# A change to a kernel

A Trainium2 kernel in Tile. Each change is traced through the code before it is run; then its result is given, and at the end why.

## The inputs

From the reference program:

~~~python
D_MODEL = 2048
BATCH = 1
SEQ = 256
DEPTH = 1
GRID_W = 64
HEAD_DIM = 128
N_Q_HEADS = 16
N_KV_HEADS = 4
Q_BLOCK = 128
ROPE_THETA = 10000.0
ROPE_AXIS_DIM = HEAD_DIM // 2
HGRN_HEADS = D_MODEL // 128
HGRN_EXPAND = 128
HGRN_HEAD_V = D_MODEL // HGRN_HEADS
HGRN_CHUNK = 64
D_FF = 4 * D_MODEL
PLE_DIM = 256
EPS = 1e-6
ATTN_Q = N_Q_HEADS * HEAD_DIM
ATTN_KV = N_KV_HEADS * HEAD_DIM
HGRN_K = HGRN_HEADS * HGRN_EXPAND
HGRN_V = HGRN_HEADS * HGRN_HEAD_V
IN_SPLITS = (ATTN_Q, ATTN_KV, ATTN_KV, HGRN_K, HGRN_K, HGRN_K, HGRN_V, HGRN_V, D_MODEL, D_MODEL)
D_IN = ATTN_Q + 2 * ATTN_KV + 3 * HGRN_K + 2 * HGRN_V + 2 * D_MODEL
kernel_name = "hybrid_gqa_axialrope_hgrn2_bidir_gated_merge"
_drawn_inputs = setup_inputs
def setup_inputs(seed: int = 0) -> dict:
    key = jax.random.key(seed)
    ks = jax.random.split(key, 20)
    f32 = jnp.float32
    nrm = lambda k, shape, scale: jax.random.normal(k, shape, f32) * scale
    gain = lambda k, shape: 1.0 + 0.05 * jax.random.normal(k, shape, f32)
    return {
        "x": jax.random.normal(ks[0], (BATCH, SEQ, D_MODEL), f32),
        "p": jax.random.normal(ks[1], (DEPTH, BATCH, SEQ, PLE_DIM), f32),
        "g_mix": gain(ks[2], (DEPTH, D_MODEL)),
        "w_in": nrm(ks[3], (DEPTH, D_MODEL, D_IN), D_MODEL ** -0.5),
        "g_q": gain(ks[4], (DEPTH, HEAD_DIM)),
        "g_k": gain(ks[5], (DEPTH, HEAD_DIM)),
        "w_o_attn": nrm(ks[6], (DEPTH, ATTN_Q, D_MODEL), ATTN_Q ** -0.5),
        "hgrn_lb": nrm(ks[7], (DEPTH + 1, 2, HGRN_K), 0.5),
        "g_hgrn": gain(ks[8], (DEPTH, HGRN_HEAD_V)),
        "w_o_hgrn": nrm(ks[9], (DEPTH, HGRN_V, D_MODEL), HGRN_V ** -0.5),
        "w_out": nrm(ks[10], (DEPTH, D_MODEL, D_MODEL), D_MODEL ** -0.5),
        "g_mlp": gain(ks[11], (DEPTH, D_MODEL)),
        "w_up": nrm(ks[12], (DEPTH, D_MODEL, D_FF), D_MODEL ** -0.5),
        "w_down": nrm(ks[13], (DEPTH, D_FF, D_MODEL), D_FF ** -0.5),
        "g_ple": gain(ks[14], (DEPTH, D_MODEL)),
        "w_ple_gate": nrm(ks[15], (DEPTH, D_MODEL, D_MODEL), D_MODEL ** -0.5),
        "w_ple": nrm(ks[16], (DEPTH, PLE_DIM, D_MODEL), PLE_DIM ** -0.5),
        "g_final": gain(ks[17], (D_MODEL,)),
    }
def setup_inputs(seed=0):
    import zlib
    import numpy as np
    out = dict(_drawn_inputs(seed))
    spreads = {}
    factors = {'g_q': 8.0, 'g_k': 8.0, 'hgrn_lb': 3.826, 'g_hgrn': 3.318, 'g_ple': 26.018}
    for name, (base, spread) in spreads.items():
        noise = np.random.default_rng([zlib.crc32(name.encode()), seed]).standard_normal(out[name].shape)
        drawn = base * np.exp(spread * noise) if base else spread * noise
        out[name] = __import__('jax').numpy.asarray(drawn.astype(out[name].dtype))
    for name, factor in factors.items():
        out[name] = (out[name] * factor).astype(out[name].dtype)
    return out
~~~

## The kernel

This version passes the check below.

~~~python
import numpy as np
import concourse.bass as bass
from concourse import mybir
F32 = mybir.dt.float32
F32R = mybir.dt.float32r
U8 = mybir.dt.uint8
AF = mybir.ActivationFunctionType
ALU = mybir.AluOpType
AX = mybir.AxisListType
PSUM = bass.MemoryType.PSUM
P = 128
D = 2048
S = 256
KT = D // P
NT = S // P
HD = 128
EPS = 1e-6
GROUPS = ["k", "v", "q0", "q1", "q2", "q3"] + [f"{c}{j}" for c in "igab" for j in range(4)]
LEVELS = (1, 2, 4, 8, 16, 32, 64)
LOAD_AHEAD = 2
PREP_AHEAD = 1
def build(tc, xT, xtok, pT, gains, gfin_in, ropet, ident_in, masks_in, ghg_in, lb_in,
          w_mov, w_st, w_oa, w_oh, w_out, w_up, w_dn, w_pg, w_ple, out):
    nc = tc.nc
    act, dve, pool, pe, sp = nc.scalar, nc.vector, nc.gpsimd, nc.tensor, nc.sync
    def view(t, off, dims):
        return bass.AP(t.tensor, t.offset + off, [list(t.ap[0])] + [list(d) for d in dims])
    MLP = ("u0", "u1", "d0", "u2", "d1", "u3", "d2", "d3")
    order = []
    def plan(arr, n, j):
        order.extend((arr, j, c) for c in range(n))
    for g in GROUPS[:6]:
        plan("in", 4, GROUPS.index(g))
    for j in range(4):
        for g in "ig":
            plan("in", 4, GROUPS.index(f"{g}{j}"))
        for h in range(4 * j, 4 * j + 4):
            order.extend(("st", 3 * h + a) for a in range(3))
    for j in range(4):
        plan("in", 4, GROUPS.index(f"a{j}"))
        plan("oa", 4, j)
        plan("in", 4, GROUPS.index(f"b{j}"))
        plan("oh", 4, j)
    for j in range(4):
        plan("out", 4, j)
    for step in MLP:
        c = int(step[1])
        if step[0] == "u":
            order.extend(("up", 16 * c + f) for f in range(16))
        else:
            for j in range(4):
                plan("dn", 4, 4 * c + j)
    order += [("ple", 0), ("ple", 1)]
    for j in range(4):
        plan("pg", 4, j)
    aps = {"in": w_mov, "st": w_st, "oa": w_oa, "oh": w_oh, "out": w_out, "up": w_up, "dn": w_dn, "pg": w_pg,
           "ple": w_ple}
    import contextlib
    with contextlib.ExitStack() as es:
        def open_pool(name, bufs=1, **kw):
            st = contextlib.ExitStack()
            p = st.enter_context(tc.tile_pool(name=name, bufs=bufs, **kw))
            return p, st
        cst, st_ = open_pool("cst"); es.enter_context(st_)
        wraw, st_ = open_pool("wraw"); es.enter_context(st_)
        com, st_ = open_pool("com"); es.enter_context(st_)
        big, st_ = open_pool("big", 6); es.enter_context(st_)
        psg, st_ = open_pool("psg", 4, space=PSUM); es.enter_context(st_)
        psm, st_ = open_pool("psm", 4, space=PSUM); es.enter_context(st_)
        cnt = [0]
        def nm(s):
            cnt[0] += 1
            return f"{s}_{cnt[0]}"
        def bigt(dt, shape):
            return big.tile(shape, dt, tag="big", name=nm("big"))
        def gps():
            return psg.tile([P, 512], F32, tag="g", name=nm("g"))
        def mps():
            return psm.tile([P, 512], F32, tag="m", name=nm("m"))
        raws, preps = {}, {}
        pos = [0, 0, 0]
        def load(i):
            key = order[i]
            r = wraw.tile([P, 2048], F32, tag="raw", bufs=3, name=nm("raw"))
            src = aps[key[0]][key[1:]]
            sp.dma_start(r, src)
            raws[i] = r
        def prep_half(i, hf):
            sl = raws[i][:, hf * 1024:(hf + 1) * 1024]
            hi = wraw.tile([P, 1024], F32R, tag="hi", bufs=4, name=nm("hi"))
            lo = wraw.tile([P, 1024], F32R, tag="lo", bufs=4, name=nm("lo"))
            act.activation(hi, sl, AF.Copy)
            dve.tensor_tensor(lo, sl, hi, ALU.subtract)
            his, los = preps.setdefault(i, ([], []))
            his.append(hi)
            los.append(lo)
        def prep(i):
            for hf in range(2):
                with tc.high_priority(None if i < 24 else 0):
                    prep_half(i, hf)
            del raws[i]
        def next_w(key):
            i = pos[0]
            assert order[i] == key, (order[i], key)
            while pos[1] < min(len(order), i + 1 + LOAD_AHEAD):
                load(pos[1]); pos[1] += 1
            while pos[2] < min(len(order), i + 1 + PREP_AHEAD):
                prep(pos[2]); pos[2] += 1
            pos[0] += 1
            return preps.pop(i)
        clock = [0.0]
        last_mm = [None]
        woven = []
        def weave(gen):
            woven.append([gen, 0.0])
        def advance(entry):
            try:
                entry[1] = clock[0] + next(entry[0])
            except StopIteration:
                woven.remove(entry)
        def tick(us):
            clock[0] += us
            for entry in woven[:2]:
                if clock[0] >= entry[1]:
                    advance(entry)
                    break
        def flush():
            while woven:
                advance(min(woven, key=lambda en: en[1]))
        def wsl(w, k, n):
            per = 1024 // n
            t = w[k // per]
            o = (k % per) * n
            return t[:, o:o + n]
        def xs(X, k):
            return X[k // 8][:, k % 8]
        def gemm_st(key, X, last=None):
            his, los = next_w(key)
            ps = gps()
            for k in range(KT):
                if k == 12 and last:
                    last()
                x = xs(X, k)
                pe.matmul(ps, wsl(his, k, P), x, start=k == 0, stop=False)
                pe.matmul(ps[:, :S], wsl(los, k, P), x[:, 0, :], start=False, stop=k == KT - 1)
                tick(0.327)
            return ps
        def merge(ps, z):
            act.activation(z, ps[:, S:], AF.Copy)
            dve.tensor_tensor(z, ps[:, :S], z, ALU.add)
            return z
        def gemm_mov(arr, j, X, last=None, stagger=False):
            ps = [gps() for _ in range(NT)]
            def chunk(c, w, ts):
                for a, ws in ((0, w[0]), (1, w[0]), (0, w[1])):
                    for kk in range(4):
                        k = 4 * c + kk
                        for t in ts:
                            last_mm[0] = pe.matmul(ps[t], xs(X, k)[:, a, t * P:(t + 1) * P], wsl(ws, kk, 512),
                                                   start=k == 0 and a == 0 and ws is w[0],
                                                   stop=k == KT - 1 and ws is w[1])
                        tick(0.216 * len(ts))
            for c in range(2 if stagger else 4):
                if c == 3 and last:
                    last()
                chunk(c, next_w((arr, j, c)), range(NT))
            if stagger:
                if last:
                    last()
                ws = [next_w((arr, j, c)) for c in (2, 3)]
                for t in range(NT):
                    for c in (2, 3):
                        chunk(c, ws[c - 2], (t,))
            return ps
        def proj(g, X):
            return gemm_mov("in", GROUPS.index(g), X)
        def to_T(srcs, X, e0, gain=None):
            yield 2.5
            for e in (e0, e0 + 2):
                tp = mps()
                for a in range(2):
                    for t in range(NT):
                        o = (e - e0 + a) * P
                        pe.transpose(tp[:, a * S + t * P:a * S + (t + 1) * P], srcs[t][:, o:o + P], ident)
                if gain is None:
                    dst = X[e // 8][:, e % 8:e % 8 + 2]
                    tv = tp.rearrange("p (e t) -> p e t", e=2)
                    act.activation(dst[:, :, 0, :], tv, AF.Copy)
                    dve.tensor_tensor(dst[:, :, 1, :], tv, dst[:, :, 0, :], ALU.subtract)
                else:
                    for a in range(2):
                        dst, tv, g = xs(X, e + a), tp[:, a * S:(a + 1) * S], gain[:, e + a:e + a + 1]
                        act.activation(dst[:, 0, :], tv, AF.Copy, scale=g)
                        dve.scalar_tensor_tensor(dst[:, 1, :], tv, g, dst[:, 0, :], ALU.mult, ALU.subtract)
                yield 0.5
        def ctile(shape, dt=F32):
            n = nm("c")
            return cst.tile(shape, dt, tag=n, name=n)
        ph1, st1 = open_pool("ph1", side="right")
        def t1(shape, tag, bufs=1, dt=F32):
            return ph1.tile(shape, dt, tag=tag, bufs=bufs, name=nm(tag))
        gn = ctile([P, 4, KT])
        ident = ctile([P, P])
        nhalf = ctile([P, 8])
        masks = ctile([P, len(LEVELS), P], U8)
        ghg = ctile([P, HD])
        lbt = ctile([P, 2, 2, KT])
        rp = t1([P, 2, 2 * NT, HD], "qT")
        mkf = t1([P, len(LEVELS), P], "pt")
        xf = bigt(F32, [P, KT, S])
        xg = bigt(F32, [P, KT, S])
        Hx = [bigt(F32R, [P, 8, 2, S]) for _ in range(2)]
        Hm = []
        quarter = lambda X, qd: X[qd // 2][:, 4 * (qd % 2):4 * (qd % 2) + 4]
        def load_x(qd):
            sp.dma_start(xf[:, 4 * qd:4 * qd + 4], xT[:, 4 * qd:4 * qd + 4])
        def split(X, src, qd, part=slice(0, 4)):
            hq = quarter(X, qd)[:, part]
            act.activation(hq[:, :, 0, :], src, AF.Copy)
            dve.tensor_tensor(hq[:, :, 1, :], src, hq[:, :, 0, :], ALU.subtract)
        def scale_x(qd, eng):
            q4 = slice(4 * qd, 4 * qd + 4)
            eng.tensor_tensor(xg[:, q4], xf[:, q4], gn[:, 0, q4].unsqueeze(2).to_broadcast([P, 4, S]), ALU.mult)
            split(Hx, xg[:, q4], qd)
        dve.memset(nhalf, -0.5)
        sp.dma_start(gn, gains)
        raws[0] = wraw.tile([P, 2048], F32, tag="raw", bufs=3, name=nm("raw"))
        for a in range(2):
            k2, w2 = slice(2 * a, 2 * a + 2), slice(1024 * a, 1024 * a + 1024)
            sp.dma_start(xf[:, k2], xT[:, k2])
            sp.dma_start(raws[0][:, w2], w_mov[order[0][1:]][:, w2])
        load_x(1)
        load(1)
        load_x(2)
        load(2)
        load_x(3)
        pos[1] = 3
        for a in range(2):
            k2 = slice(2 * a, 2 * a + 2)
            dve.tensor_tensor(xg[:, k2], xf[:, k2], gn[:, 0, k2].unsqueeze(2).to_broadcast([P, 2, S]), ALU.mult)
            split(Hx, xg[:, k2], 0, k2)
            prep_half(0, a)
        scale_x(1, dve)
        scale_x(2, pool)
        prep(1)
        scale_x(3, pool)
        pos[2] = 2
        def rsq(outt, v, n):
            pool.tensor_tensor(outt, v, nhalf[:, :n], ALU.pow)
        def bcast_r(rt, R):
            ps = mps()
            for t in range(NT):
                pe.matmul(ps[:, t * P:(t + 1) * P], rt[:, t:t + 1].to_broadcast([P, P]), ident,
                          start=True, stop=True)
            dve.tensor_copy(R, ps[:, :S])
        rtok = ctile([P, NT])
        rtok_s = ctile([P, NT])
        xss = ctile([P, NT, 2])
        R0 = t1([P, S], "R0")
        ropeg = t1([P, 2, 2, NT, HD], "ropeg")
        lmx = ctile([P, 2, KT])
        lex = ctile([P, 2, 2, KT])
        lsum = ctile([P, 2, KT])
        low = ctile([P, 2, KT])
        oml = ctile([P, 2, KT])
        have_r = []
        def setup():
            for ap, src in ((ident, ident_in), (rp, ropet), (mkf, masks_in), (ghg, ghg_in), (lbt, lb_in)):
                sp.dma_start(ap, src)
            yield 12.0
            xt = bigt(F32, [P, NT, D])
            for t in range(NT):
                for a in range(2):
                    with tc.issue_after(last_mm[0].ins):
                        xh = xt[:, t, 1024 * a:1024 * a + 1024]
                        sp.dma_start(xh, xtok[t][:, 1024 * a:1024 * a + 1024])
                        act.activation(xh, xh, AF.Square, accum_out=xss[:, t, a:a + 1])
                    yield 2.6
            dve.tensor_tensor(rtok, xss[:, :, 0], xss[:, :, 1], ALU.add)
            dve.tensor_scalar(rtok, rtok, 1.0 / D, EPS, ALU.mult, ALU.add)
            rsq(rtok, rtok, NT)
            dve.tensor_scalar(rtok_s, rtok, HD ** -0.5, None, ALU.mult)
            for w in (1, 0):
                for t in range(NT):
                    for a in range(2):
                        pool.tensor_tensor(ropeg[:, w, a, t], rp[:, 0, NT * a + t], rp[:, 1, 2 * w + a], ALU.mult)
            have_r.append(True)
            yield 20.0
            with tc.issue_after(last_mm[0].ins):
                bcast_r(rtok, R0)
            dve.tensor_copy(masks, mkf)
            Hm.extend(bigt(F32R, [P, 8, 2, S]) for _ in range(2))
            for qd in range(4):
                xq = xg[:, 4 * qd:4 * qd + 4]
                pool.tensor_tensor(xq, xq, R0.unsqueeze(1).to_broadcast([P, 4, S]), ALU.mult)
                split(Hm, xq, qd)
                yield 3.0
            dve.tensor_tensor(lmx, lbt[:, 0], lbt[:, 1], ALU.max)
            dve.tensor_tensor(lex, lbt, lmx.unsqueeze(1).to_broadcast([P, 2, 2, KT]), ALU.subtract)
            act.activation(lex, lex, AF.Exp)
            dve.tensor_tensor(lsum, lex[:, 0], lex[:, 1], ALU.add)
            dve.reciprocal(lsum, lsum)
            dve.tensor_tensor(low, lex[:, 0], lsum, ALU.mult)
            dve.tensor_tensor(oml, lex[:, 1], lsum, ALU.mult)
        def heads_T(ps, w, tag, pause):
            zas = []
            for t in range(NT):
                ss = t1([P, 4], "ss", 2)
                scr = t1([P, HD], "scr", 2)
                for h in range(4):
                    act.activation(scr, ps[t][:, h * HD:(h + 1) * HD], AF.Square,
                                   scale=rtok_s[:, t:t + 1], accum_out=ss[:, h:h + 1])
                rs = t1([P, 4], "rs", 2)
                dve.tensor_scalar(rs, ss, EPS, None, ALU.add)
                rsq(rs, rs, 4)
                dve.tensor_scalar(rs, rs, rtok[:, t:t + 1], None, ALU.mult)
                zn = com.tile([P, 4, HD], F32, tag="ya", bufs=2, name=nm("zn"))
                for h in range(4):
                    act.activation(zn[:, h], ps[t][:, h * HD:(h + 1) * HD], AF.Copy, scale=rs[:, h:h + 1])
                za = t1([P, 4, HD], "za", 2)
                zb = t1([P, 4, HD], "zb", 1)
                cg = ropeg[:, w, 0, t].unsqueeze(1).to_broadcast([P, 4, HD])
                dve.tensor_tensor(za, zn, cg, ALU.mult)
                zs = view(zn, HD // 2, [[HD, 4], [-HD // 2, 2], [1, HD // 2]])
                sg = view(ropeg[:, w, 1, t], 0, [[0, 4], [HD // 2, 2], [1, HD // 2]])
                dve.tensor_tensor(zb.rearrange("p h (a b) -> p h a b", a=2), zs, sg, ALU.mult)
                dve.tensor_tensor(za, za, zb, ALU.add)
                zas.append(za)
            yield pause
            dstT = t1([P, 4, 2, S], tag, 1, F32R)
            for t in range(NT):
                tp = mps()
                for h in range(4):
                    pe.transpose(tp[:, h * P:(h + 1) * P], zas[t][:, h], ident)
                tv = tp.rearrange("p (h t) -> p h t", h=4)
                hi, lo = (dstT[:, :, a, t * P:(t + 1) * P] for a in range(2))
                act.activation(hi, tv, AF.Copy)
                dve.tensor_tensor(lo, tv, hi, ALU.subtract)
                yield 2.0 if t == 0 else 3.0
            return dstT
        kT = None
        def make_kT(ps):
            nonlocal kT
            while not have_r:
                yield 0.5
            kT = yield from heads_T(ps, 1, "kT", 18.0)
        va = t1([P, NT, 2, 512], "va", 1, F32R)
        TERMS = ((0, 0), (1, 0), (0, 1))
        SC = HD ** -0.5
        def attend(j, ps):
            qT = yield from heads_T(ps, 0, "qT", 7.0)
            probs, pts = {}, {}
            for i in range(6):
                if i < 4:
                    sc = mps()
                    for t in range(NT):
                        for n, (a, b) in enumerate(TERMS):
                            pe.matmul(sc[:, t * S:(t + 1) * S], qT[:, i, a, t * P:(t + 1) * P], kT[:, j, b],
                                      start=n == 0, stop=n == 2)
                    mx = t1([P, NT], "mx", 2)
                    dve.tensor_reduce(mx, sc.rearrange("p (t s) -> p t s", t=NT), AX.X, ALU.max)
                    dve.tensor_scalar(mx, mx, -SC, None, ALU.mult)
                    pr = com.tile([P, NT, S], F32, tag="yb", bufs=2, name=nm("pr"))
                    sm = t1([P, NT], "sm", 2)
                    for t in range(NT):
                        act.activation(pr[:, t], sc[:, t * S:(t + 1) * S], AF.Exp, bias=mx[:, t:t + 1], scale=SC,
                                       accum_out=sm[:, t:t + 1])
                    dve.reciprocal(sm, sm)
                    for t in range(NT):
                        dve.tensor_scalar(pr[:, t], pr[:, t], sm[:, t:t + 1], None, ALU.mult)
                    probs[i] = pr
                    yield 1.5
                if 0 <= i - 2 < 4:
                    pt = pts.pop(i - 2)
                    av = mps()
                    for s in range(NT):
                        for n, (a, b) in enumerate(TERMS):
                            pe.matmul(av[:, :S], va[:, s, a, j * HD:(j + 1) * HD], pt[:, s, b],
                                      start=s == n == 0, stop=s == NT - 1 and n == 2)
                    o = xs(OA, 4 * j + i - 2)
                    act.activation(o[:, 0, :], av[:, :S], AF.Copy)
                    dve.tensor_tensor(o[:, 1, :], av[:, :S], o[:, 0, :], ALU.subtract)
                    yield 1.5
                if 0 <= i - 1 < 4:
                    pr = probs.pop(i - 1)
                    tp = mps()
                    for s in range(NT):
                        for t in range(NT):
                            pe.transpose(tp[:, s * S + t * P:s * S + (t + 1) * P], pr[:, t, s * P:(s + 1) * P], ident)
                    pt = t1([P, NT, 2, S], "pt", 1, F32R)
                    tv = tp.rearrange("p (s t) -> p s t", s=NT)
                    act.activation(pt[:, :, 0], tv, AF.Copy)
                    dve.tensor_tensor(pt[:, :, 1], tv, pt[:, :, 0], ALU.subtract)
                    pts[i - 1] = pt
                yield 3.0
        weave(setup())
        ps = proj("k", Hx)
        weave(make_kT(ps))
        ps = proj("v", Hx)
        assert have_r
        for t in range(NT):
            act.activation(va[:, t, 0], ps[t], AF.Copy, scale=rtok[:, t:t + 1])
            dve.scalar_tensor_tensor(va[:, t, 1], ps[t], rtok[:, t:t + 1], va[:, t, 0], ALU.mult, ALU.subtract)
        OA = [bigt(F32R, [P, 8, 2, S]) for _ in range(2)]
        for j in range(4):
            weave(attend(j, proj(f"q{j}", Hx)))
        ps_i0 = proj("i0", Hm)
        flush()
        st1.close()
        ph2, st2 = open_pool("ph2", side="right")
        def t2(shape, tag, bufs=2, dt=F32):
            return ph2.tile(shape, dt, tag=tag, bufs=bufs, name=nm(tag))
        OH = [bigt(F32R, [P, 8, 2, S]) for _ in range(2)]
        def scan_head(h, q, T, vi, gg):
            hh = h % 4
            KK = t2([P, 2, S], "KK")
            dve.tensor_scalar(KK, T, -1.0, 1.0, ALU.mult, ALU.add)
            KS = t2([P, S], "KS", 1)
            pool.tensor_tensor(KS, KK[:, 0], KK[:, 1], ALU.add)
            QQ = t2([P, 2, S], "QQ")
            dve.tensor_tensor(QQ, q.unsqueeze(1).to_broadcast([P, 2, S]), view(T, S, [[-S, 2], [1, S]]), ALU.mult)
            SD = t2([P, NT, P], "SD")
            tiles = lambda ap: ap[:, :S].rearrange("p (t s) -> p t s", t=NT)
            def merged(t, off, L, n):
                return view(t, off, [[2 * L, n], [S + L, 2], [1, L]])
            def keys(L):
                kc = t2([P, S], "kc")
                act.activation(kc.rearrange("p (n a b) -> p n a b", a=2, b=L), merged(KK, 0, L, S // (2 * L)), AF.Copy)
                return kc
            kc = keys(1)
            yield 5.0
            for li, L in enumerate(LEVELS):
                pl = mps()
                for t in range(NT):
                    pe.matmul(pl[:, t * P:(t + 1) * P], kc[:, t * P:(t + 1) * P], merged(QQ, t * P, L, P // (2 * L)),
                              start=True, stop=True)
                nb = S // L
                kv, qv = merged(KK, 0, L, nb // 2), merged(QQ, 0, L, nb // 2)
                dve.tensor_tensor(kv, kv, view(T, 1, [[2, nb // 2], [nb - 1, 2], [0, L]]), ALU.mult)
                if L < 64:
                    kc = keys(2 * L)
                dve.tensor_tensor(qv, qv, view(T, nb + 1, [[2, nb // 2], [-(nb + 1), 2], [0, L]]), ALU.mult)
                if li == 0:
                    act.activation(SD, tiles(pl), AF.Copy)
                else:
                    dve.copy_predicated(SD, masks[:, li].unsqueeze(1).to_broadcast([P, NT, P]), tiles(pl))
                if L < 64:
                    Tn = t2([P, 2, nb // 2], f"T{2 * L}", 1)
                    pool.tensor_tensor(Tn, view(T, 0, [[nb, 2], [2, nb // 2]]),
                                       view(T, 1, [[nb, 2], [2, nb // 2]]), ALU.mult)
                    T = Tn
                if L == 2:
                    pd = mps()
                    for t in range(NT):
                        pe.matmul(pd[:, t * P:(t + 1) * P], KS[:, t * P:(t + 1) * P], q[:, t * P:(t + 1) * P],
                                  start=True, stop=True)
                    dve.copy_predicated(SD, masks[:, 0].unsqueeze(1).to_broadcast([P, NT, P]), tiles(pd))
                yield {1: 3.5, 64: 2.6}.get(L, 2.0)
            px = mps()
            pe.matmul(px[:, P:2 * P], KK[:, 0, 0:P], QQ[:, 1, P:2 * P], start=True, stop=True)
            pe.matmul(px[:, 0:P], KK[:, 1, P:2 * P], QQ[:, 0, 0:P], start=True, stop=True)
            SX = t2([P, NT, P], "SX", 1)
            act.activation(SX, tiles(px), AF.Copy)
            yield 2.0
            po = mps()
            for t in range(NT):
                ov = po[:, t * P:(t + 1) * P]
                pe.matmul(ov, SD[:, t], vi[:, t, hh * P:(hh + 1) * P], start=True, stop=False)
                pe.matmul(ov, SX[:, t], vi[:, 1 - t, hh * P:(hh + 1) * P], start=False, stop=True)
            ss = t2([P, NT], "ss")
            og = t2([P, NT, P], "og", 1)
            for t in range(NT):
                act.activation(og[:, t], po[:, t * P:(t + 1) * P], AF.Square, scale=HD ** -0.5,
                               accum_out=ss[:, t:t + 1])
            dve.tensor_scalar(ss, ss, EPS, None, ALU.add)
            rsq(ss, ss, NT)
            for t in range(NT):
                dve.scalar_tensor_tensor(og[:, t], po[:, t * P:(t + 1) * P], ss[:, t:t + 1],
                                         gg[:, t, hh * P:(hh + 1) * P], ALU.mult, ALU.mult)
            yield 4.0
            tp = mps()
            for t in range(NT):
                pe.transpose(tp[:, t * P:(t + 1) * P], og[:, t], ident)
            o = xs(OH, h)
            act.activation(o[:, 0, :], tp[:, :S], AF.Copy)
            dve.tensor_tensor(o[:, 1, :], tp[:, :S], o[:, 0, :], ALU.subtract)
        for j in range(4):
            ps = proj(f"i{j}", Hm) if j else ps_i0
            vi = t2([P, NT, 512], "vi")
            for t in range(NT):
                act.activation(vi[:, t], ps[t], AF.Copy)
            ps = proj(f"g{j}", Hm)
            gg = t2([P, NT, 512], "gg")
            for t in range(NT):
                act.activation(gg[:, t], ps[t], AF.Sigmoid)
                dve.tensor_tensor(gg[:, t], ps[t], gg[:, t], ALU.mult)
                g4 = gg[:, t].rearrange("p (h v) -> p h v", h=4)
                pool.tensor_tensor(g4, g4, ghg.unsqueeze(1).to_broadcast([P, 4, HD]), ALU.mult)
            for h in range(4 * j, 4 * j + 4):
                ps = gemm_st(("st", 3 * h), Hm)
                q = t2([P, S], "q")
                sg = t2([P, S], "sg")
                merge(ps, q)
                act.activation(sg, q, AF.Sigmoid)
                dve.tensor_tensor(q, q, sg, ALU.mult)
                T = t2([P, 2, S], "T1")
                for d in range(2):
                    ps = gemm_st(("st", 3 * h + 1 + d), Hm)
                    merge(ps, T[:, d])
                    act.activation(T[:, d], T[:, d], AF.Sigmoid)
                    dve.tensor_scalar(T[:, d], T[:, d], oml[:, d, h:h + 1], low[:, d, h:h + 1], ALU.mult, ALU.add)
                weave(scan_head(h, q, T, vi, gg))
        ctok = lambda tag: [com.tile([P, 512], F32, tag=tag, bufs=2, name=nm(tag)) for _ in range(NT)]
        MX = None
        for j in range(4):
            ya, yb = ctok("ya"), ctok("yb")
            ps = proj(f"a{j}", Hm)
            for t in range(NT):
                act.activation(ya[t], ps[t], AF.Sigmoid)
            ps = gemm_mov("oa", j, OA)
            for t in range(NT):
                dve.tensor_tensor(ya[t], ps[t], ya[t], ALU.mult)
            ps = proj(f"b{j}", Hm)
            for t in range(NT):
                act.activation(yb[t], ps[t], AF.Sigmoid)
            if j == 0:
                flush()
                st2.close()
                ph3, st3 = open_pool("ph3", side="right")
                MX = [ph3.tile([P, 8, 2, S], F32R, tag=f"MX{i}", name=nm("MX")) for i in range(2)]
            ps = gemm_mov("oh", j, OH)
            for t in range(NT):
                dve.tensor_tensor(yb[t], ps[t], yb[t], ALU.mult)
                dve.tensor_tensor(ya[t], ya[t], yb[t], ALU.add)
            weave(to_T(ya, MX, 4 * j))
        xr = bigt(F32, [P, NT, D])
        for t in range(NT):
            sp.dma_start(xr[:, t], xtok[t])
        H1 = [bigt(F32R, [P, 8, 2, S]) for _ in range(2)]
        rows = lambda j: [xr[:, t, 512 * j:512 * j + 512] for t in range(NT)]
        sums = [ctile([P, NT, 4]) for _ in range(3)]
        rr = [ctile([P, NT]) for _ in range(3)]
        def squares(i, j, t):
            act.activation(junk(), rows(j)[t], AF.Square, accum_out=sums[i][:, t, j:j + 1])
        def row_r(i, ts=slice(0, NT)):
            r = rr[i][:, ts]
            dve.tensor_reduce(r, sums[i][:, ts], AX.X, ALU.add)
            dve.tensor_scalar(r, r, 1.0 / D, EPS, ALU.mult, ALU.add)
            rsq(r, r, ts.stop - ts.start)
        junk = lambda: com.tile([P, 512], F32, tag="yb", bufs=2, name=nm("junk"))
        for j in range(4):
            ps = gemm_mov("out", j, MX, last=flush)
            for t in range(NT):
                dve.tensor_tensor(rows(j)[t], ps[t], rows(j)[t], ALU.add)
                squares(0, j, t)
            weave(to_T(rows(j), H1, 4 * j, gn[:, 1]))
        UA = UB = Hp = t4 = None
        r1s = ctile([P, NT])
        for step in MLP:
            c = int(step[1])
            if step[0] == "u":
                for f in range(16):
                    ps = gemm_st(("up", c * 16 + f), H1, last=flush if c == f == 0 else None)
                    if c == f == 0:
                        st3.close()
                        ph4, st4 = open_pool("ph4", side="right")
                        def t4(shape, tag, bufs=2, dt=F32):
                            return ph4.tile(shape, dt, tag=tag, bufs=bufs, name=nm(tag))
                        row_r(0)
                        dve.tensor_tensor(r1s, rr[0], rr[0], ALU.mult)
                        UA = [bigt(F32R, [P, 8, 2, S]) for _ in range(2)]
                        UB = [t4([P, 8, 2, S], f"UB{i}", 1, F32R) for i in range(2)]
                    r = merge(ps, t4([P, S], "r"))
                    uu = t4([P, S], "uu")
                    dve.scalar_tensor_tensor(uu, r, 0.0, r, ALU.max, ALU.mult)
                    u = xs(UA if c % 2 == 0 else UB, f)
                    act.activation(u[:, 0, :], uu, AF.Copy)
                    dve.tensor_tensor(u[:, 1, :], uu, u[:, 0, :], ALU.subtract)
                continue
            if c == 3:
                Hp = [bigt(F32R, [P, 8, 2, S]) for _ in range(2)]
            for j in range(4):
                ps = gemm_mov("dn", 4 * c + j, UA if c % 2 == 0 else UB)
                for t in range(NT):
                    xj = rows(j)[t]
                    dve.scalar_tensor_tensor(xj, ps[t], r1s[:, t:t + 1], xj, ALU.mult, ALU.add)
                    if c == 3:
                        squares(1, j, t)
                if c == 3:
                    weave(to_T(rows(j), Hp, 4 * j, gn[:, 2]))
        pH = bigt(F32R, [P, 2, 2, S])
        pf = com.tile([P, 2, S], F32, tag="ya", bufs=2, name=nm("pf"))
        gfin = bigt(F32, [P, D])
        sp.dma_start(pf, pT)
        sp.dma_start(gfin, gfin_in)
        act.activation(pH[:, :, 0, :], pf, AF.Copy)
        dve.tensor_tensor(pH[:, :, 1, :], pf, pH[:, :, 0, :], ALU.subtract)
        PP = bigt(F32, [P, NT, D])
        for c in range(2):
            his, los = next_w(("ple", c))
            for j in (2 * c, 2 * c + 1):
                ps = [gps() for _ in range(NT)]
                for a, ws in ((0, his), (1, his), (0, los)):
                    for k in range(2):
                        for t in range(NT):
                            pe.matmul(ps[t], pH[:, k, a, t * P:(t + 1) * P], wsl(ws, 2 * (j % 2) + k, 512),
                                      start=k == 0 and a == 0 and ws is his, stop=k == 1 and ws is los)
                        tick(0.433)
                for t in range(NT):
                    act.activation(PP[:, t, 512 * j:512 * j + 512], ps[t], AF.Copy)
        row_r(1)
        for j in range(4):
            ps = gemm_mov("pg", j, Hp, last=flush, stagger=j == 3)
            for t in range(NT):
                z = com.tile([P, 512], F32, tag="ya", bufs=2, name=nm("z"))
                xj = rows(j)[t]
                act.activation(z, ps[t], AF.Sigmoid, scale=rr[1][:, t:t + 1])
                dve.tensor_tensor(z, z, PP[:, t, 512 * j:512 * j + 512], ALU.mult)
                dve.tensor_tensor(xj, xj, z, ALU.add)
                squares(2, j, t)
                if j < 3:
                    pool.tensor_tensor(xj, xj, gfin[:, 512 * j:512 * j + 512], ALU.mult)
                    continue
                row_r(2, slice(t, t + 1))
                r = rr[2][:, t:t + 1]
                for i in range(4):
                    xi = rows(i)[t]
                    if i == 3:
                        dve.scalar_tensor_tensor(xi, xi, r, gfin[:, 512 * i:512 * i + 512], ALU.mult, ALU.mult)
                    elif i % 2 == 0:
                        dve.tensor_scalar(xi, xi, r, None, ALU.mult)
                    else:
                        act.activation(xi, xi, AF.Copy, scale=r)
                    sp.dma_start(out[t][:, 512 * i:512 * i + 512], xi)
        st4.close()
def _stationary(w, n):
    return np.ascontiguousarray(w.reshape(KT, P, n, P).transpose(2, 1, 0, 3).reshape(n, P, D))
def _moving(w):
    return np.ascontiguousarray(w.reshape(4, 4, P, -1, 512).transpose(3, 0, 2, 1, 4).reshape(-1, 4, P, D))
def _feat(v):
    return np.moveaxis(v.reshape(v.shape[:-1] + (KT, P)), -1, 0)
def kernel(x, p, g_mix, w_in, g_q, g_k, w_o_attn, hgrn_lb, g_hgrn, w_o_hgrn, w_out,
           g_mlp, w_up, w_down, g_ple, w_ple_gate, w_ple, g_final):
    import concourse.bacc as bacc
    import concourse.tile as tile
    from concourse.bass_utils import run_bass_kernel_spmd
    A = lambda a: np.asarray(a)
    x, p, w_in = A(x)[0], A(p)[0, 0], A(w_in)[0]
    perm = np.concatenate([np.r_[0:32], np.r_[64:96], np.r_[32:64], np.r_[96:128]])
    o = 0
    cols = {}
    for name, n in (("q", 2048), ("k", 512), ("v", 512), ("qr", 2048), ("ff", 2048), ("fb", 2048),
                    ("i", 2048), ("g", 2048), ("ga", 2048), ("gr", 2048)):
        cols[name] = w_in[:, o:o + n]
        o += n
    def hperm(w):
        return w.reshape(D, -1, HD)[:, :, perm].reshape(D, -1)
    cols["q"], cols["k"] = hperm(cols["q"]), hperm(cols["k"])
    w_mov = np.concatenate([_moving(cols[c]) for c in ("k", "v", "q", "i", "g", "ga", "gr")])
    sq, sf, sb = (_stationary(cols[c], 16) for c in ("qr", "ff", "fb"))
    w_st = np.stack([sq, sf, sb], 1).reshape(48, P, D)
    w_dn = _moving(A(w_down)[0].reshape(4, D, D).transpose(1, 0, 2).reshape(D, 4 * D))
    w_pl = np.ascontiguousarray(A(w_ple)[0].reshape(2, P, 2, 2, 512).transpose(2, 1, 3, 0, 4).reshape(2, P, D))
    gains = np.stack([_feat(A(g)) for g in (A(g_mix)[0], A(g_mlp)[0], A(g_ple)[0], A(g_final))], 1)
    t = np.arange(S)
    inv = (10000.0 ** (-np.arange(0, 64, 2, dtype=np.float32) / 64)).astype(np.float32)
    ar = (t // 64).astype(np.float32)[:, None] * inv
    ac = (t % 64).astype(np.float32)[:, None] * inv
    ang = np.concatenate([ar, ac], 1).astype(np.float32)
    cos = np.concatenate([np.cos(ang), np.cos(ang)], 1)
    sin = np.concatenate([-np.sin(ang), np.sin(ang)], 1)
    tok = lambda a: a.reshape(NT, P, HD).transpose(1, 0, 2)
    rope = np.zeros((P, 2, 2 * NT, HD), np.float32)
    rope[:, 0, :NT], rope[:, 0, NT:] = tok(cos), tok(sin)
    for w, g in enumerate((A(g_q)[0], A(g_k)[0])):
        rope[:, 1, 2 * w] = g[perm][None]
        rope[:, 1, 2 * w + 1] = np.roll(g[perm], HD // 2)[None]
    ii = np.arange(P)
    masks = np.stack([ii[:, None] == ii[None]] +
                     [(ii[:, None] // (2 * L) == ii[None] // (2 * L)) & (ii[:, None] // L != ii[None] // L)
                      for L in LEVELS[1:]], 1).astype(np.float32)
    feed = {
        "xT": np.ascontiguousarray(x.reshape(S, KT, P).transpose(2, 1, 0)),
        "xtok": np.ascontiguousarray(x.reshape(NT, P, D)),
        "pT": np.ascontiguousarray(p.reshape(S, 2, P).transpose(2, 1, 0)),
        "gains": np.ascontiguousarray(gains),
        "gfin_in": np.ascontiguousarray(np.broadcast_to(A(g_final)[None], (P, D))),
        "ropet": rope,
        "ident_in": np.eye(P, dtype=np.float32),
        "masks_in": masks,
        "ghg_in": np.ascontiguousarray(np.broadcast_to(A(g_hgrn)[0][None], (P, HD))),
        "lb_in": np.ascontiguousarray(_feat(A(hgrn_lb))),
        "w_mov": w_mov,
        "w_st": w_st,
        "w_oa": _moving(A(w_o_attn)[0]),
        "w_oh": _moving(A(w_o_hgrn)[0]),
        "w_out": _moving(A(w_out)[0]),
        "w_up": _stationary(A(w_up)[0], 64),
        "w_dn": w_dn,
        "w_pg": _moving(A(w_ple_gate)[0]),
        "w_ple": w_pl,
    }
    nc = bacc.Bacc("TRN2", target_bir_lowering=False, num_devices=1)
    args = [nc.dram_tensor(n, a.shape, mybir.dt.from_np(a.dtype), kind="ExternalInput").ap() for n, a in feed.items()]
    out = nc.dram_tensor("out_x", (NT, P, D), F32, kind="ExternalOutput").ap()
    with tile.TileContext(nc) as tc:
        build(tc, *args, out)
    r = run_bass_kernel_spmd(nc, [feed], core_ids=[0])
    return np.asarray(r.results[0]["out_x"]).reshape(1, S, D)
~~~

## The check

Each version is built for the chip and then run in the instruction-level simulator with its race detector on. The run must end, and the outputs must be finite and agree with the reference within bounds. A version can fail by a data race, a semaphore race, a deadlock, NaN or inf, wrong values, a read of memory that it has not written, or a refusal by the build. The simulator fills memory that was never written with NaN and refuses most reads of bytes that still belong to an earlier tile. Tile gives a tile its slot at its first write; tiles of one tag take their slots in the order in which the code first writes them, while other ready work may be reordered; a deadlock over slots is found when the kernel is built.

## Change 1, to the kernel above

~~~diff
--- before.py
+++ after.py
@@ -152,14 +152,14 @@
         def gemm_mov(arr, j, X, last=None, stagger=False):
             ps = [gps() for _ in range(NT)]
             def chunk(c, w, ts):
-                for a, ws in ((0, w[0]), (1, w[0]), (0, w[1])):
-                    for kk in range(4):
-                        k = 4 * c + kk
-                        for t in ts:
+                for kk in range(4):
+                    k = 4 * c + kk
+                    for t in ts:
+                        for a, ws in ((0, w[0]), (0, w[1]), (1, w[0])):
                             last_mm[0] = pe.matmul(ps[t], xs(X, k)[:, a, t * P:(t + 1) * P], wsl(ws, kk, 512),
                                                    start=k == 0 and a == 0 and ws is w[0],
-                                                   stop=k == KT - 1 and ws is w[1])
-                        tick(0.216 * len(ts))
+                                                   stop=k == KT - 1 and a == 1)
+                    tick(0.65 * len(ts))
             for c in range(2 if stagger else 4):
                 if c == 3 and last:
                     last()
~~~

### Trace

1. The hunk, line by line.
- The loops in `chunk` become kk, then t, then term. The terms are reordered to (hi,hi), (x hi, w lo), (x lo, w hi). This touches the two `gps()` banks, Hx/Hm/OA/OH/MX/UA/UB/Hp and the weight tiles.
- `stop` is now keyed on `a == 1`.
- `tick` moves outside the term loop: 4 calls of 0.65·len(ts) per chunk, replacing 12 of 0.216·len(ts). It decides when woven generators emit, so it touches their tags, among them `m`, `qT`, `pt`, `big`.

2. Are the accumulation flags right? For ps[t], k=0: (0,w[0]) has start True. (0,w[1]) fails `ws is w[0]`, and (1,w[0]) fails `a == 0`. At k=15 only the third term has a==1, so stop falls on the last matmul. Each ps[t] is [128,512] fp32, one 2 KiB bank, so the other t's start clears a different bank's bits; the Trainium skill gives the zero region as one bank. With kk=3, `wsl` takes tile 1, offset 512. The same 96 products per projection are summed in another order. This closes as correct.

3. Total clock: a chunk was 12×0.432=5.18, and is now 4×1.3=5.2. The time is kept, but `tick` ends with `break` after one `advance`, so a projection offers 16 chances, where it offered 48. Every yield is rounded up to a multiple of 1.3: 1.5→2 ticks, 2→2, 3→3, 7→6, 18→14, 20→16.

4. Does `assert have_r` hold? Ticks count from proj k: k is 1-16, v 17-32, q0 33-48. setup runs at tick 1, then tick 11 (14.3 ≥ 13.3). Four 2.6 pauses follow, each 2 or 3 ticks by float rounding, so `have_r.append(True)` comes at tick 19 to 23, before 32. It holds, and `last_mm[0]` is set by then.

5. Are Hm and kT present in time? setup resumes 16 ticks later, at 35 to 39, and ends at 47 to 51; `proj("i0", Hm)` starts after tick 112. make_kT runs heads_T at about 20 to 24, waits 14, and ends near 39 to 43, apart from a tick or so of contention. Attend 0 is woven after tick 48, so it is within `woven[:2]` and starts at 49. Both are present.

6. Do two attends overlap on `dstT = t1([P, 4, 2, S], tag, 1, F32R)`, tag `qT`, one slot? Count ticks from q1's first, as 1.
Attend 0: heads 1; transposes 7 and 9; sc0 12; pause end 14; sc1 17; tp(probs0) 19; sc2 22; av0 24; tp(probs1) 26; sc3 29.
Attend 1 is woven after 16: heads 17; transposes 23 and 25; its first scores 28.
No two fall on the same tick, so the `break` delays neither.

7. The emission order for tag `m` is therefore: A0 sc2 (22), A1 tp0 (23), A0 av0 (24), A1 tp1 (25), A0 tp1 (26), A1 sc0 (28), A0 sc3 (29). Can A1's qT be written at 23? Its slot holds A0's qT, which is still read by A0 sc3: `qT[:, i, a, ...]` with i=3. The release waits for all accessors, so the write `act.activation(hi, tv, AF.Copy)` waits for A0 sc3's matmuls.

8. Can A0 sc3 run ahead? Its `sc = mps()` is of tag `m`, and first writes of a tag go in code order, so it comes after A1 sc0's first write. That matmul reads A1's qT, which has not been written. The cycle is: A1 qT write → release of A0 qT → A0 sc3 → A1 sc0's first write → A1 qT write. Reordering of other ready work does not cut it, since the order within the tag is fixed.

9. Did the old spacing have this? With ticks of 0.432 (7→17, 2→5, 3→7, 1.5→4), A0 sc3 falls at tick 67. A1 starts at 49, its transposes are at 66 and 71, and its sc0 at 78. Only A1's first transpose precedes sc3; it holds one of four `m` banks, and sc3 comes before A1 sc0. There was no cycle, so the coarser tick makes it.

10. Remaining places: late attends leave q2's `g` tiles unread when i0 wants slots. Those reads do not depend on i0, so that alone would only wait. `big` order stays Hm before OA, since OA's first write is at tick 24 of q1. Operand engines and shapes are unchanged.

11. The arithmetic of the regrouped matmuls is sound. The fault lies in the changed tick count, which puts attend 1's first score tile ahead of attend 0's last one over a single `qT` slot. It rests on trace-time counts, so it is met on every schedule. The forecast is a slot deadlock found at the build.

Verdict before the run: it deadlocks (chance of passing: 8 in 100).

### Result

The version deadlocked.

~~~text
DeadlockException: Deadlock detected!
Tile pt_239_1271 (needed by I-1272, InstActivation from kernel.py::392) is waiting for a slot of tag 'pt' of pool 'ph1' (bufs=1); all of that tag's slots are held by pt_237_1257.
Tile za_314_1682 (needed by I-1684, InstTensorTensor from kernel.py::323) is waiting for a slot of tag 'za' of pool 'ph1' (bufs=2); all of that tag's slots are held by za_266_1429, za_272_1449.
Tile zb_321_1703 (needed by I-1705, InstTensorTensor from kernel.py::326) is waiting for a slot of tag 'zb' of pool 'ph1' (bufs=1); all of that tag's slots are held by zb_315_1683.
Tile g_408_2141 (needed by I-2142, InstMatmult from kernel.py::144) is waiting for a slot of tag 'g' of pool 'psg' (bufs=4); all of that tag's slots are held by g_274_1454, g_275_1455, g_380_1986, g_381_1987.
Tile hi_413_2183 (needed by I-2185, InstActivation from kernel.py::92) is waiting for a slot of tag 'hi' of pool 'wraw' (bufs=4); all of that tag's slots are held by hi_398_2092, hi_400_2096, hi_404_2133, hi_406_2137.
Tile raw_424_2275 (needed by I-2276, InstDMACopy from kernel.py::86) is waiting for a slot of tag 'raw' of pool 'wraw' (bufs=3); all of that tag's slots are held by raw_403_2131, raw_412_2181, raw_418_2228.
If the tiles on a line above must be live at the same time, raise bufs= for their tag or give some of them another tag.
  line 706, in kernel: with tile.TileContext(nc) as tc:
~~~

## Trying a fix

The message names `pt`, not the `qT` of step 8: `pt_239` waits for `pt_237`. Continuing step 6's count, attend 1 writes its first `pt` at tick 37 and attend 0 its fourth at 38; only `m_238` is named between. Attend 0's last `av` comes at 41, attend 1's first `av` at 42. The former needs `pt_239`; the latter must release `pt_237`, yet its `m` tile likely follows the former's in tag order. `za_266` and `za_272`, attend 2's, and the other lines wait behind. `tick(0.65 * len(ts))`, four chances a chunk, set this order off. A repair can restore twelve steps of 0.216·len(ts); doing so at the tick covers every tag, where more `pt` slots would cure one. The regrouped matmuls stay.

~~~diff
--- before.py
+++ after.py
@@ -160,5 +160,6 @@
                                                    start=k == 0 and a == 0 and ws is w[0],
                                                    stop=k == KT - 1 and a == 1)
-                    tick(0.65 * len(ts))
+                    for _ in range(3):
+                        tick(0.216 * len(ts))
             for c in range(2 if stagger else 4):
                 if c == 3 and last:
~~~

Three ticks after each kk give twelve per chunk with the old increments, and `next_w` is still called between chunks. Every generator then advances at the same tick as in the passing kernel, so first writes within each tag keep their old order. What moves is only a generator's place among at most six matmuls of one kk. Sums are regrouped in fp32, with start and stop still on each bank's first and last matmul. A hidden scheduling effect remains possible but is unlikely. Chance of passing: 94 in 100.

The patched version passed the check.

The run confirms that the regrouped matmuls pass once the tick steps are restored; it does not show `pt` to be the only tag at risk, and the patched version was not run on a chip. The patch cures the fault by order alone. Restoring the twelve steps is one repair, not one that the kernel must have: a second `pt` slot, if it fits, would also break this cycle, but it was not tried. It gives up the coarser tick, and three ticks now fall together after each kk, where generators could advance between terms. The one-slot `pt` and `qT` tags still rest on tick counts.

## Why change 1 failed

The deciding rule, that tiles of one tag are first written in code order, comes from the check's statement. After the change the `m` tile of attend 0's last `av`, emitted at tick 41, precedes that of attend 1's first `av`, emitted at 42. The first cannot be written before `pt_239`, `pt_239` waits for the slot of `pt_237`, and `pt_237` is released only after the second has read it. That order is fixed by the code, not merely likely, and it closes the cycle. Before the change attend 0's fourth `pt` fell at tick 86, the `av` that reads it at 93 and attend 1's first `pt` at 94, so attend 0 was done with the tag first. Restoring the twelve steps per chunk restores these counts; nothing in the code enforces them.

On a chip. The build stops while the instructions are being ordered, so no program exists and nothing reaches a chip.

The trace in hindsight. The outcome was reached by a wrong cause: `qT` instead of `pt`, though step 3's coarser ticks are the root.
- Step 6, "No two fall on the same tick": attend 0's second score and attend 1's heads both fall on 17, and after that delay attend 0's first `av` and attend 1's first transpose both fall on 24. Attend 1 runs at 18, 25, 27, with `sc0` at 30.
- Steps 7, 8 and 11: "A1 sc0 (28), A0 sc3 (29)" is reversed; `sc3` at 29 precedes `sc0` at 30, so no `qT` cycle exists.
- Step 9, "66 and 71, and its sc0 at 78": the clash at 71 gives 72 and 79.
- Step 5, "starts after tick 112": q3 takes ticks 81 to 96, so `proj("i0", Hm)` starts after 96; the conclusion stands.
- Step 10, "tick 24 of q1": that is tick 8 of q2.
- Step 10, "leave q2's `g` tiles unread": attend 2 emits its reads of them at 48, the last tick of q3, before i0's tiles are asked for.

To carry over. When a change alters how often woven generators advance, replay both generators with the one-advance `break` and check every tag they share whose slots can all be held at once, here `pt` as well as `qT`. Compare the order of its tiles with the order of the `m` tiles written by the matmuls that read them.
